# Softmax minus one-hot labels over the rows of a logits tensor

A Trainium2 kernel in Tile, and a series of changes to it. Each change is traced through the code, then its result is given.

The 8192 rows are handled as 64 row tiles of 128 partitions by 8192 columns, which rotate through six places in `X` (three slots of two rows, 192 KiB per partition). `nc.sync` loads the tiles, VectorE takes the negated maximum, the reciprocal of the sum and the subtraction of the one-hot, and ScalarE runs the exponential with its sum, scales by the reciprocal and issues the stores. A setup stage turns the labels through TensorE into one column per row tile and places a 16-bit column index in PSUM, using the last place of `X` as its source. Everything runs in one critical section whose order comes from hand-counted semaphores: `got` and `put` per place for the row DMAs, and one counter per row parity for each compute step. Ten rounds of six rows run in hardware loops on VectorE and ScalarE, and the last four rows are written out after them.

## The reference

~~~python
import numpy as np
def setup_inputs():
    batch, seq_len, vocab = 8, 1024, 8192
    logits = np.random.randn(batch, seq_len, vocab).astype(np.float32)
    labels = np.random.randint(0, vocab, (batch, seq_len)).astype(np.int32)
    return {
        "logits": logits,
        "labels": labels,
    }
def reference(logits: np.ndarray, labels: np.ndarray) -> np.ndarray:
    logits_max = np.max(logits, axis=-1, keepdims=True)
    exp_logits = np.exp(logits - logits_max)
    softmax = exp_logits / np.sum(exp_logits, axis=-1, keepdims=True)
    batch, seq_len, vocab = logits.shape
    one_hot = np.zeros_like(logits)
    batch_idx = np.arange(batch)[:, None]
    seq_idx = np.arange(seq_len)[None, :]
    one_hot[batch_idx, seq_idx, labels] = 1.0
    return (softmax - one_hot).astype(np.float32)
import numpy as _np_drawn
_drawn = setup_inputs
def setup_inputs():
    _np_drawn.random.seed(115843249)
    return _drawn()
~~~

## The kernel

This version passes the check below.

~~~python
from contextlib import ExitStack
import concourse.bass as bass
import concourse.tile as tile
from concourse import mybir
from concourse._compat import with_exitstack
P = 128
G = 2
SLOTS = 3
R = SLOTS * G
LAST = 4
@with_exitstack
def kernel_body(
    ctx: ExitStack,
    tc: tile.TileContext,
    logits: bass.AP,
    labels: bass.AP,
    out: bass.AP,
):
    nc = tc.nc
    fp32 = mybir.dt.float32
    i32 = mybir.dt.int32
    i16 = mybir.dt.int16
    Act = mybir.ActivationFunctionType
    Alu = mybir.AluOpType
    x_nv = logits.flatten_outer_dims()
    o_nv = out.flatten_outer_dims()
    N, V = x_nv.shape
    T = N // P
    B = T // G
    lab_bp = labels.rearrange("a b -> (a b)").rearrange("(b q) -> b q", q=G * P)
    x_b = x_nv.rearrange("(b p j) v -> b p j v", p=P, j=G)
    o_b = o_nv.rearrange("(b p j) v -> b p j v", p=P, j=G)
    const = ctx.enter_context(tc.tile_pool(name="const", bufs=1))
    psum = ctx.enter_context(tc.tile_pool(name="psum", bufs=1, space=bass.MemoryType.PSUM))
    X = const.tile([P, SLOTS, G, V], fp32)
    lab_raw = const.tile([B, G * P], labels.dtype)
    lab_f = const.tile([B, G, P], fp32)
    ident = const.tile([B, B], fp32)
    lab = const.tile([P, G, B], fp32)
    m, s, r = (const.tile([P, T], fp32, name=n) for n in ("m", "s", "r"))
    iota = psum.tile([P, V], i16)
    lab_ps = iota[:].bitcast(fp32)[:, :T].rearrange("p (j b) -> p j b", j=G)
    with tc.tile_critical():
        sem = tc.alloc_semaphore
        got = [[sem(f"got{i}{q}") for q in range(2)] for i in range(SLOTS)]
        put = [[sem(f"put{i}{q}") for q in range(2)] for i in range(SLOTS)]
        lab_got, dve, pe, pool = (sem(n) for n in ("lab_got", "dve", "pe", "pool"))
        count = {}
        def run(engine, waits, counter, method, **operands):
            for w in waits[:-1]:
                engine.wait_ge(*w)
            instruction = getattr(engine, method)(**operands)
            for w in waits[-1:]:
                instruction._wait_ge(*w)
            step = 16 if method == "dma_start" else 1
            instruction.then_inc(counter, step)
            count[counter.name] = count.get(counter.name, 0) + step
            return counter, count[counter.name]
        w_raw = run(nc.scalar, [], lab_got, "dma_start", out=lab_raw[:], in_=lab_bp)
        w = run(nc.gpsimd, [], pool, "memset", ap=ident[:], constant=0.0)
        w_ident = run(
            nc.gpsimd, [w], pool, "affine_select",
            out=ident[:], in_=ident[:], compare_op=Alu.not_equal, fill=1.0,
            base=0, pattern=[[-1, B]], channel_multiplier=1,
        )
        made = X[:, SLOTS - 1, G - 1, :].bitcast(i16)[:, :V]
        w_made = run(
            nc.gpsimd, [], pool, "iota", out=made, pattern=[[1, V]], base=0, channel_multiplier=0
        )
        step = mybir.dt.size(labels.dtype) // 4
        lab32 = lab_raw[:].bitcast(i32).rearrange("b (p j s) -> b j p s", j=G, s=step)
        w_lab = run(nc.vector, [w_raw], dve, "tensor_copy", out=lab_f[:], in_=lab32[:, :, :, 0])
        for j in range(G):
            w = run(
                nc.tensor, [w_ident, w_lab], pe, "transpose",
                out=lab_ps[:, j, :], in_=lab_f[:, j, :], identity=ident[:],
            )
        w_turned = run(nc.vector, [w], dve, "tensor_copy", out=lab[:], in_=lab_ps)
        w_iota = run(
            nc.vector, [w_turned, w_made], dve, "tensor_scalar",
            out=iota[:].bitcast(i32), in0=made.bitcast(i32), scalar1=0, scalar2=None, op0=Alu.bitwise_or,
        )
        def per_parity(name):
            return [sem(f"{name}{j}") for j in range(G)]
        max_of, exp_of, inv_of, scl_of, sub_of = map(per_parity, ("max", "exp", "inv", "scl", "sub"))
        def slot(k):
            return X[:, k // G, k % G, :]
        def column(a, k):
            return a[:, k : k + 1]
        def load(t):
            b, j = divmod(t, G)
            k = t % R
            after = [(put[k // G][q], t // R * 16) for q in range(G)] if t >= R else []
            after = after[j : j + 1] or [w_iota] * (t == R - 1)
            run(nc.sync, after, got[k // G][j], "dma_start", out=slot(k), in_=x_b[b, :, j, :])
        def row_max(k, n):
            run(
                nc.vector, [(got[k // G][k % G], n)], max_of[k % G], "tensor_reduce",
                out=column(m, k), in_=slot(k), axis=mybir.AxisListType.X, op=Alu.max, negate=True,
            )
        def row_exp(k, n):
            run(
                nc.scalar, [(max_of[k % G], n)], exp_of[k % G], "activation", out=slot(k),
                in_=slot(k), func=Act.Exp, bias=column(m, k), scale=1.0, accum_out=column(s, k),
            )
        def invert(k, n):
            run(
                nc.vector, [(exp_of[k % G], n)], inv_of[k % G], "reciprocal",
                out=column(r, k), in_=column(s, k),
            )
        def row_scale(k, n, c=slice(0, V)):
            run(
                nc.scalar, [(inv_of[k % G], n)], scl_of[k % G], "activation", out=slot(k)[:, c],
                in_=slot(k)[:, c], func=Act.Copy, bias=0.0, scale=column(r, k),
            )
        def subtract(k, n, label, c=slice(0, V)):
            run(
                nc.vector, [(scl_of[k % G], n)], sub_of[k % G], "scalar_tensor_tensor",
                out=slot(k)[:, c], in0=iota[:, c], scalar=label, in1=slot(k)[:, c],
                op0=Alu.is_equal, op1=Alu.subtract, reverse1=True,
            )
        def store(k, n, target, c=slice(0, V)):
            run(
                nc.scalar, [(sub_of[k % G], n)], put[k // G][k % G], "dma_start",
                out=target[:, c], in_=slot(k)[:, c],
            )
        def counter(engine, first):
            reg = engine.alloc_register(f"from{first}")
            engine.reg_mov(reg, first)
            return reg
        ROUNDS = T // R
        for t in range(T):
            load(t)
        row_max(0, 16)
        row_exp(0, 1)
        done = [counter(nc.vector, q + 1) for q in range(SLOTS)]
        landed = counter(nc.vector, 16)
        with nc.vector.Fori(0, ROUNDS * SLOTS, SLOTS) as b:
            for k in range(R):
                invert(k, done[k // G])
                if k == R - 1:
                    nc.vector.reg_add(landed, landed, 16)
                row_max((k + 1) % R, landed)
                subtract(k, done[k // G], lab[:, k % G, bass.ds(b + k // G, 1)])
            for reg in done:
                nc.vector.reg_add(reg, reg, SLOTS)
        done = [counter(nc.scalar, q + 1) for q in range(SLOTS)]
        with nc.scalar.Fori(0, ROUNDS * SLOTS, SLOTS) as b:
            for k in range(R):
                row_scale(k, done[k // G])
                if k == R - 1:
                    for reg in done[: SLOTS - 1]:
                        nc.scalar.reg_add(reg, reg, SLOTS)
                row_exp((k + 1) % R, done[(k + 1) % R // G])
                target = o_b[bass.ds(b + k // G, 1), :, k % G, :]
                store(k, done[k // G], target.rearrange("o p v -> (o p) v"))
            nc.scalar.reg_add(done[-1], done[-1], SLOTS)
        for t in range(ROUNDS * R, T - 1):
            k, n = t % R, t // G + 1
            invert(k, n)
            row_max(k + 1, 16 * (ROUNDS + 1))
            row_scale(k, n)
            row_exp(k + 1, n + k % G)
            subtract(k, n, lab[:, t % G, t // G : t // G + 1])
            store(k, n, o_b[t // G, :, t % G, :])
        k, n = (T - 1) % R, B
        invert(k, n)
        for q in range(4):
            c = slice(q * V // 4, (q + 1) * V // 4)
            row_scale(k, n, c)
            subtract(k, n + q, lab[:, G - 1, B - 1 : B], c)
        half = V // 2
        store(k, n + 1, o_b[B - 1, :, G - 1, :], slice(0, half))
        store(k, n + 3, o_b[B - 1, :, G - 1, :], slice(half, V))
        stored = {}
        for t in range(T):
            stored[t % R] = stored.get(t % R, 0) + 16
        stored[k] += 16
        for q in sorted(range(R), key=lambda q: (q - k - 1) % R):
            nc.scalar.wait_ge(put[q // G][q % G], stored[q])
_INS = ['logits', 'labels']
_OUTS = [((8, 1024, 8192), 'float32')]
def kernel(**inputs):
    import numpy as _np
    import concourse.bacc as _bacc
    import concourse.tile as _tile
    from concourse import mybir as _mybir
    from concourse.bass_utils import run_bass_kernel_spmd as _run
    nc = _bacc.Bacc("TRN2", target_bir_lowering=False, num_devices=1)
    arrays, args = {}, []
    for name in _INS:
        a = _np.ascontiguousarray(inputs[name])
        if a.dtype.kind in "iu":
            a = a.astype(_np.int64)
        arrays[f"in_{name}_dram"] = a
        args.append(nc.dram_tensor(f"in_{name}_dram", a.shape, _mybir.dt.from_np(a.dtype), kind="ExternalInput").ap())
    for i, (shape, dtype) in enumerate(_OUTS):
        dt = _mybir.dt.from_np(_np.dtype(dtype))
        args.append(nc.dram_tensor(f"out_{i}_dram", shape, dt, kind="ExternalOutput").ap())
    with _tile.TileContext(nc) as tc:
        kernel_body(tc, *args)
    r = _run(nc, [arrays], core_ids=[0])
    got = tuple(r.results[0][f"out_{i}_dram"] for i in range(len(_OUTS)))
    return got[0]
~~~

## The check

Each version is built for the chip and then run in the instruction-level simulator with its race detector on. The run must end, and the outputs must be finite and agree with the reference within bounds. A version can fail by a data race (a PSUM bank conflict among them), a semaphore race, a deadlock, NaN or inf, wrong values, a read of memory that it has not written, or a refusal by the build. The simulator fills memory that was never written with NaN and refuses most reads of bytes that still belong to an earlier tile. Tile gives a tile its slot at its first write; tiles of one tag take their slots in the order in which the code first writes them, while other ready work may be reordered; a deadlock over slots is found when the kernel is built.

## Change 1, to the kernel above

~~~diff
--- before.py
+++ after.py
@@ -30,9 +30,11 @@
     lab_bp = labels.rearrange("a b -> (a b)").rearrange("(b q) -> b q", q=G * P)
     x_b = x_nv.rearrange("(b p j) v -> b p j v", p=P, j=G)
     o_b = o_nv.rearrange("(b p j) v -> b p j v", p=P, j=G)
+    X_at = -(-nc.sbuf_base // 32) * 32
+    X = ctx.enter_context(nc.sbuf_tensor("X", [P, SLOTS, G, V], fp32))
+    row_0 = nc.alloc_sbuf_tensor_at("row_0", [P, V], fp32, offset=X_at)
     const = ctx.enter_context(tc.tile_pool(name="const", bufs=1))
     psum = ctx.enter_context(tc.tile_pool(name="psum", bufs=1, space=bass.MemoryType.PSUM))
-    X = const.tile([P, SLOTS, G, V], fp32)
     lab_raw = const.tile([B, G * P], labels.dtype)
     lab_f = const.tile([B, G, P], fp32)
     ident = const.tile([B, B], fp32)
@@ -40,9 +42,12 @@
     m, s, r = (const.tile([P, T], fp32, name=n) for n in ("m", "s", "r"))
     iota = psum.tile([P, V], i16)
     lab_ps = iota[:].bitcast(fp32)[:, :T].rearrange("p (j b) -> p j b", j=G)
-    with tc.tile_critical():
-        sem = tc.alloc_semaphore
-        got = [[sem(f"got{i}{q}") for q in range(2)] for i in range(SLOTS)]
+    sem = tc.alloc_semaphore
+    got = [[sem(f"got{i}{q}") for q in range(2)] for i in range(SLOTS)]
+    first = nc.scalar.dma_start(out=row_0[:], in_=x_b[0, :, 0, :])
+    first.then_inc(got[0][0], 16)
+    tc.no_tile_sem_insts.add(first.ins.name)
+    with tc.tile_critical() as section:
         put = [[sem(f"put{i}{q}") for q in range(2)] for i in range(SLOTS)]
         lab_got, dve, pe, pool = (sem(n) for n in ("lab_got", "dve", "pe", "pool"))
         count = {}
@@ -56,7 +61,7 @@
             instruction.then_inc(counter, step)
             count[counter.name] = count.get(counter.name, 0) + step
             return counter, count[counter.name]
-        w_raw = run(nc.scalar, [], lab_got, "dma_start", out=lab_raw[:], in_=lab_bp)
+        w_raw = run(nc.sync, [], lab_got, "dma_start", out=lab_raw[:], in_=lab_bp)
         w = run(nc.gpsimd, [], pool, "memset", ap=ident[:], constant=0.0)
         w_ident = run(
             nc.gpsimd, [w], pool, "affine_select",
@@ -129,7 +134,7 @@
             engine.reg_mov(reg, first)
             return reg
         ROUNDS = T // R
-        for t in range(T):
+        for t in range(1, T):
             load(t)
         row_max(0, 16)
         row_exp(0, 1)
@@ -176,8 +181,15 @@
         for t in range(T):
             stored[t % R] = stored.get(t % R, 0) + 16
         stored[k] += 16
-        for q in sorted(range(R), key=lambda q: (q - k - 1) % R):
+        for q in sorted(range(R), key=lambda q: (q - k - 1) % R)[:-1]:
             nc.scalar.wait_ge(put[q // G][q % G], stored[q])
+    last = nc.gpsimd.alloc_register("last")
+    for step in (nc.gpsimd.reg_mov(last, stored[k]), nc.gpsimd.wait_ge(put[k // G][k % G], last)):
+        tc.add_manual_dep(
+            getattr(step, "ins", step), section.name,
+            mybir.DependencyInfo(mybir.DependencyClass.NoSync, mybir.DependencyReason.DATA),
+            reason="the last row's store ends the program",
+        )
 _INS = ['logits', 'labels']
 _OUTS = [((8, 1024, 8192), 'float32')]
 def kernel(**inputs):
~~~

The change places `X` by hand with `row_0` over its start, loads row 0 from `nc.scalar` before the critical section, moves the label load to `nc.sync`, and moves one final wait to `nc.gpsimd` after the section. Two things are to be checked: whether `first` fills exactly the bytes of `slot(0)` and is ordered before their use by `got[0][0]`, and whether the program's end waits for every store.

`row_0` is `[P, V]` in fp32, 32 KiB per partition, and `slot(0)` is `X[:, 0, 0, :]`, the first 32 KiB of `X`. `first` brings `x_b[0, :, 0, :]` there and adds 16 to `got[0][0]`. The loop now starts at row 1, so nothing else counts on `got[0][0]` before `load(6)`. `row_max(0, 16)` waits for the full 16, which the Trainium skill's page "DMA: Bandwidth & Descriptors" gives as the sign that all data has landed. Bytes and order agree, but `row_0` and `X` are two allocations, and no instruction ahead of `row_max(0, 16)` writes slot 0 under the name `X`.

At the end `nc.scalar` waits for places 4, 5, 0, 1 and 2, and `nc.gpsimd` waits for `put[1][1]` at 192. Every store is covered.

The `tensor_reduce` of `row_max(0, 16)` reads `slot(0)` through `X` while those bytes belong to `row_0`, their writer. The simulator refuses such a read. A chip knows only addresses and would find row 0 there.

Verdict: it reads memory that it has not written, or goes out of bounds.

Result: the version read memory that it had not written, or went out of bounds.

~~~text
RuntimeError: Attempt to read data for sbuf tensor X (id: 6) accessed memory that's potentially conflicting with
  - row_0_55 (line 35, id: 7)
~~~

## Change 2, to the kernel above

This one passes the check and is taken as given; some later changes start from it.

~~~diff
--- before.py
+++ after.py
@@ -40,7 +40,7 @@
     m, s, r = (const.tile([P, T], fp32, name=n) for n in ("m", "s", "r"))
     iota = psum.tile([P, V], i16)
     lab_ps = iota[:].bitcast(fp32)[:, :T].rearrange("p (j b) -> p j b", j=G)
-    with tc.tile_critical():
+    with tc.tile_critical() as section:
         sem = tc.alloc_semaphore
         got = [[sem(f"got{i}{q}") for q in range(2)] for i in range(SLOTS)]
         put = [[sem(f"put{i}{q}") for q in range(2)] for i in range(SLOTS)]
@@ -176,8 +176,15 @@
         for t in range(T):
             stored[t % R] = stored.get(t % R, 0) + 16
         stored[k] += 16
-        for q in sorted(range(R), key=lambda q: (q - k - 1) % R):
+        for q in sorted(range(R), key=lambda q: (q - k - 1) % R)[:-1]:
             nc.scalar.wait_ge(put[q // G][q % G], stored[q])
+    last = nc.gpsimd.alloc_register("last")
+    for step in (nc.gpsimd.reg_mov(last, stored[k]), nc.gpsimd.wait_ge(put[k // G][k % G], last)):
+        tc.add_manual_dep(
+            getattr(step, "ins", step), section.name,
+            mybir.DependencyInfo(mybir.DependencyClass.NoSync, mybir.DependencyReason.DATA),
+            reason="the last row's store ends the program",
+        )
 _INS = ['logits', 'labels']
 _OUTS = [((8, 1024, 8192), 'float32')]
 def kernel(**inputs):
~~~

## Change 3, on top of change 2

This one passes the check and is taken as given; a later change starts from it.

~~~diff
--- before.py
+++ after.py
@@ -30,9 +30,11 @@
     lab_bp = labels.rearrange("a b -> (a b)").rearrange("(b q) -> b q", q=G * P)
     x_b = x_nv.rearrange("(b p j) v -> b p j v", p=P, j=G)
     o_b = o_nv.rearrange("(b p j) v -> b p j v", p=P, j=G)
+    X_at = -(-nc.sbuf_base // 32) * 32
+    X = ctx.enter_context(nc.sbuf_tensor("X", [P, SLOTS, G, V], fp32))
+    row_0 = nc.alloc_sbuf_tensor_at("row_0", [P, V], fp32, offset=X_at)
     const = ctx.enter_context(tc.tile_pool(name="const", bufs=1))
     psum = ctx.enter_context(tc.tile_pool(name="psum", bufs=1, space=bass.MemoryType.PSUM))
-    X = const.tile([P, SLOTS, G, V], fp32)
     lab_raw = const.tile([B, G * P], labels.dtype)
     lab_f = const.tile([B, G, P], fp32)
     ident = const.tile([B, B], fp32)
@@ -183,7 +185,7 @@
         tc.add_manual_dep(
             getattr(step, "ins", step), section.name,
             mybir.DependencyInfo(mybir.DependencyClass.NoSync, mybir.DependencyReason.DATA),
-            reason="the last row's store ends the program",
+            reason="the store of the last row ends the program",
         )
 _INS = ['logits', 'labels']
 _OUTS = [((8, 1024, 8192), 'float32')]
~~~

## Change 4, to the kernel above

~~~diff
--- before.py
+++ after.py
@@ -7,6 +7,7 @@
 G = 2
 SLOTS = 3
 R = SLOTS * G
+WIDE = [False for b in range(32)]
 LAST = 4
 @with_exitstack
 def kernel_body(
@@ -91,8 +92,15 @@
             b, j = divmod(t, G)
             k = t % R
             after = [(put[k // G][q], t // R * 16) for q in range(G)] if t >= R else []
-            after = after[j : j + 1] or [w_iota] * (t == R - 1)
-            run(nc.sync, after, got[k // G][j], "dma_start", out=slot(k), in_=x_b[b, :, j, :])
+            if WIDE[b] and j == 0:
+                after = after or [w_iota] * (b == SLOTS - 1)
+                run(nc.sync, after, got[k // G][0], "dma_start", out=X[:, k // G], in_=x_b[b])
+                nc.sync.sem_inc(got[k // G][1], 16)
+            elif not WIDE[b]:
+                run(
+                    nc.sync, after[j : j + 1], got[k // G][j], "dma_start",
+                    out=slot(k), in_=x_b[b, :, j, :],
+                )
         def row_max(k, n):
             run(
                 nc.vector, [(got[k // G][k % G], n)], max_of[k % G], "tensor_reduce",
~~~

The change adds a table `WIDE`, False for every `b`, and rewrites `load` with a branch for one transfer per row pair and a branch for single rows. Two things are to be checked: whether the load of row `R - 1` starts only after `w_iota` has read `made`, and whether each load with `t >= R` waits for the `put` count of the slot that it refills.

`made` is the first 16 KiB of `X[:, SLOTS - 1, G - 1, :]`, which is `slot(5)`. Pool's `iota` writes it, and VectorE's `tensor_scalar` reads it after `w_turned` and `w_made`, giving `w_iota`. `load(5)` has `b = 2`, `j = 1`, and `WIDE[2]` is False, so it takes the `elif`. There `after` is empty because `t < R`, and `after[j : j + 1]` is empty too. The term `[w_iota]` now stands only in the `WIDE[b]` branch, which no `b` enters, so `load(5)` is issued with no wait.

For `t >= R` the slice `after[j : j + 1]` still picks `put[k // G][j]` at `t // R * 16`, the count of the place being refilled. That place holds.

The five loads ahead of `load(5)` carry no waits either, so `nc.sync` issues all six at once. The write of row 5 into `slot(5)` and the `iota` write of the same bytes have no semaphore between them. On a chip row 5 can be overwritten with indices, or logits can be copied into the column index in PSUM. This is a race of two writes.

Verdict: it fails with a data race.

Result: the version failed with a data race.

~~~text
RaceCondition: Single-core race (core 0)
WRITE(X_61) without proper synchronization with prior op WRITE(X_61) which is Pool instruction #8, but this WRITE is only synchronized with Pool instructions through #4. The current op is SDMA packets on HWDGE queue of SP (qSPDynamicHW) engines 0,1,2,3,4,5,6,7,8,9,10,11,12,13,14,15 (#5 on engine 0).
Prior Instruction I-77 :  PL Iota out=[dt.int16@X_61_set+81920:[[98304, 128], [1, 8192]]] pattern=[[1, 8192]] base=0 channel_multiplier=0  update:S[pool]++1
Current Instruction I-91 :  SP DMACopy out=[dt.float32@X_61_set+40960:[[49152, 128], [1, 8192]]] in=[dt.float32@in_logits_dram_set+4202496:[[16384, 128], [1, 8192]]] queue=qSPDynamicHW mode=Copy oob_is_err=True cce_op=AluOpType.bypass single_packet=False ant_dge_precooked=True  update:S[got21]+=16
~~~

## Change 5, on top of change 2

~~~diff
--- before.py
+++ after.py
@@ -129,7 +129,7 @@
             engine.reg_mov(reg, first)
             return reg
         ROUNDS = T // R
-        for t in range(T):
+        for t in range(1, T):
             load(t)
         row_max(0, 16)
         row_exp(0, 1)
@@ -183,7 +183,7 @@
         tc.add_manual_dep(
             getattr(step, "ins", step), section.name,
             mybir.DependencyInfo(mybir.DependencyClass.NoSync, mybir.DependencyReason.DATA),
-            reason="the last row's store ends the program",
+            reason="the store of the last row ends the program",
         )
 _INS = ['logits', 'labels']
 _OUTS = [((8, 1024, 8192), 'float32')]
~~~

The change starts the loop of `load(t)` calls at row 1 instead of row 0 and rewords a reason string. Two things are to be checked: whether `slot(0)` holds row 0 of the logits when `row_max(0, 16)` reads it, and whether `got[0][0]` reaches each count that `row_max` waits for exactly when the matching row has landed.

`row_max(0, 16)` reads `slot(0)` and waits for `got[0][0]` at 16. With `range(1, T)` no `load(0)` is issued, so nothing brings row 0. The first instruction that raises `got[0][0]` is `load(6)`, the next row with `t % R == 0`.

`load(6)` waits for `put[0][0]` at `6 // 6 * 16` = 16. Only the store of row 0 gives those 16, and `nc.scalar` issues it inside its loop, after `row_exp(0, 1)`. `row_exp(0, 1)` waits for `max_of[0]` at 1, which `row_max(0, 16)` alone can give first. The counts after that would be off as well: the ten loads 6 to 60 bring `got[0][0]` to 160, while `landed` reaches 176. The first wait blocks before that matters.

So loads 1 to 5 go out, and then `nc.sync` stands at `load(6)` with `put[0][0]` at 0, ScalarE at `row_exp(0, 1)` with `max_of[0]` at 0, and VectorE at `row_max(0, 16)` with `got[0][0]` at 0. Each waits for the next, and the circle is closed.

Verdict: it deadlocks.

Result: the version deadlocked.

~~~text
DeadlockException: Deadlock detected!
simulate(): machine quiescent with 8 timeline(s) still parked — deadlock:
  Core 0: SP waits for ACT, ACT waits for DVE, DVE waits for SP.
  The program has branches, so an instruction said to be still to come may never run.
  Core 0: SP is stuck at I-91 (DMACopy, kernel.py:52): put00 (Sem106) is 0 and must be >= 16. ACT I-194 (DMACopy, kernel.py:52) would add 16, but comes 11 instructions after I-150, where ACT is stuck; 1 more instruction would add to it.
  Core 0: ACT is stuck at I-150 (Activation, kernel.py:52): max0 (Sem116) is 0 and must be >= 1. DVE I-149 (TensorReduce, kernel.py:52) would add 1, but DVE is stuck at it; 4 more instructions would add to it.
[cut]
~~~

## Change 6, to the kernel above

~~~diff
--- before.py
+++ after.py
@@ -7,6 +7,7 @@
 G = 2
 SLOTS = 3
 R = SLOTS * G
+WIDE = [0 < b < SLOTS for b in range(32)]
 LAST = 4
 @with_exitstack
 def kernel_body(
@@ -91,8 +92,15 @@
             b, j = divmod(t, G)
             k = t % R
             after = [(put[k // G][q], t // R * 16) for q in range(G)] if t >= R else []
-            after = after[j : j + 1] or [w_iota] * (t == R - 1)
-            run(nc.sync, after, got[k // G][j], "dma_start", out=slot(k), in_=x_b[b, :, j, :])
+            if WIDE[b] and j == 0:
+                after = after or [w_iota] * (b == SLOTS - 1)
+                run(nc.sync, after, got[k // G][0], "dma_start", out=X[:, k // G], in_=x_b[b])
+                nc.sync.sem_inc(got[k // G][1], 16)
+            elif not WIDE[b]:
+                run(
+                    nc.sync, after[j : j + 1], got[k // G][j], "dma_start",
+                    out=slot(k), in_=x_b[b, :, j, :],
+                )
         def row_max(k, n):
             run(
                 nc.vector, [(got[k // G][k % G], n)], max_of[k % G], "tensor_reduce",
@@ -162,7 +170,13 @@
             row_scale(k, n)
             row_exp(k + 1, n + k % G)
             subtract(k, n, lab[:, t % G, t // G : t // G + 1])
-            store(k, n, o_b[t // G, :, t % G, :])
+            if t == T - 3:
+                run(
+                    nc.scalar, [(sub_of[1], n)], put[k // G][1], "dma_start",
+                    out=o_b[t // G], in_=X[:, k // G],
+                )
+            elif t == T - 2:
+                store(k, n, o_b[t // G, :, t % G, :])
         k, n = (T - 1) % R, B
         invert(k, n)
         for q in range(4):
@@ -176,6 +190,7 @@
         for t in range(T):
             stored[t % R] = stored.get(t % R, 0) + 16
         stored[k] += 16
+        stored[k - G - 1] -= 16
         for q in sorted(range(R), key=lambda q: (q - k - 1) % R):
             nc.scalar.wait_ge(put[q // G][q % G], stored[q])
 _INS = ['logits', 'labels']
~~~

The change loads the row pairs of blocks 1 and 2 with one transfer each, raising the second `got` by `sem_inc`, and stores block `T // G - 2` with one transfer. Two things are to be checked: whether each odd row's `row_max` runs only after its pair's transfer has completed, and whether the joint store follows both rows' `subtract` and matches the counts in `stored`.

`load(2)` fills `X[:, 1]` and counts 16 on `got[1][0]`; `sem_inc` then raises `got[1][1]` without waiting for data. `load(4)` does the same for `X[:, 2]`, after `w_iota`, since the pair covers `made`. Rows 3 and 5 issue nothing. In VectorE's loop `row_max(2)` waits for `got[1][0]` at 16 and stands ahead of `row_max(3)`, and `row_max(4)` waits for `got[2][0]` ahead of `row_max(5)`. The Trainium skill's page "PSUM — Partial Sum Buffer" states that VectorE's queue is strict FIFO, so each odd row's maximum comes after its pair's full count. `load(9)` and `load(11)` lift the odd counts to 32 as `landed` expects.

The joint store is issued at `t = 61` with `n = 31` and reads `X[:, 0]`, rows 60 and 61. It waits for `sub_of[1]` at 31, the subtraction of row 61. Row 60's subtraction stands earlier in the same queue, with a reciprocal and a maximum between them. Row 60 has no store of its own, so `put[0][0]` ends at 160, and `stored[0]` is 176 - 16 = 160. `put[0][1]` reaches its 176 with the joint store.

Verdict: it passes the check.

Result: the version passed the check.

## Change 7, on top of change 2

~~~diff
--- before.py
+++ after.py
@@ -56,7 +56,7 @@
             instruction.then_inc(counter, step)
             count[counter.name] = count.get(counter.name, 0) + step
             return counter, count[counter.name]
-        w_raw = run(nc.scalar, [], lab_got, "dma_start", out=lab_raw[:], in_=lab_bp)
+        w_raw = run(nc.sync, [], lab_got, "dma_start", out=lab_raw[:], in_=lab_bp)
         w = run(nc.gpsimd, [], pool, "memset", ap=ident[:], constant=0.0)
         w_ident = run(
             nc.gpsimd, [w], pool, "affine_select",
@@ -183,7 +183,7 @@
         tc.add_manual_dep(
             getattr(step, "ins", step), section.name,
             mybir.DependencyInfo(mybir.DependencyClass.NoSync, mybir.DependencyReason.DATA),
-            reason="the last row's store ends the program",
+            reason="the store of the last row ends the program",
         )
 _INS = ['logits', 'labels']
 _OUTS = [((8, 1024, 8192), 'float32')]
~~~

The change issues the label load into `lab_raw` from `nc.sync` instead of `nc.scalar` and rewords a reason string. Two things are to be checked: whether the copy into `lab_f` still waits until `lab_got` shows the whole label transfer landed, and whether the label load stands on `nc.sync` ahead of every wait that depends on it, the one on `w_iota` included.

`run(nc.sync, [], lab_got, "dma_start", ...)` adds 16 to `lab_got` and returns `(lab_got, 16)` as `w_raw`. No other instruction raises `lab_got`. The `tensor_copy` into `lab_f` carries `[w_raw]`, so it reads `lab_raw` only at the full count of that one transfer. The wait names a semaphore and no queue, so the engine that issues the transfer does not alter what it shows.

The label load is the first instruction on `nc.sync` in the section and has no wait. Behind it come loads 0 to 4, also without waits, and then `load(5)`, the first to wait, for `w_iota`, which is `dve` at 3. That count needs `w_made` from Pool and `w_turned` at 2, which needs both transposes on `pe`, which need `w_ident` from Pool and `w_lab` at 1, which needs `lab_got`. All of these run on VectorE, TensorE and Pool, and the only link to `nc.sync` is the label load already issued ahead of `load(5)`. No circle forms. `nc.scalar` now begins with `row_exp(0, 1)`, which waits on `max_of[0]` alone.

Verdict: it passes the check.

Result: the version passed the check.

## Change 8, on top of change 3

~~~diff
--- before.py
+++ after.py
@@ -42,9 +42,12 @@
     m, s, r = (const.tile([P, T], fp32, name=n) for n in ("m", "s", "r"))
     iota = psum.tile([P, V], i16)
     lab_ps = iota[:].bitcast(fp32)[:, :T].rearrange("p (j b) -> p j b", j=G)
+    sem = tc.alloc_semaphore
+    got = [[sem(f"got{i}{q}") for q in range(2)] for i in range(SLOTS)]
+    first = nc.scalar.dma_start(out=row_0[:], in_=x_b[0, :, 0, :])
+    first.then_inc(got[0][0], 16)
+    tc.no_tile_sem_insts.add(first.ins.name)
     with tc.tile_critical() as section:
-        sem = tc.alloc_semaphore
-        got = [[sem(f"got{i}{q}") for q in range(2)] for i in range(SLOTS)]
         put = [[sem(f"put{i}{q}") for q in range(2)] for i in range(SLOTS)]
         lab_got, dve, pe, pool = (sem(n) for n in ("lab_got", "dve", "pe", "pool"))
         count = {}
@@ -58,7 +61,7 @@
             instruction.then_inc(counter, step)
             count[counter.name] = count.get(counter.name, 0) + step
             return counter, count[counter.name]
-        w_raw = run(nc.scalar, [], lab_got, "dma_start", out=lab_raw[:], in_=lab_bp)
+        w_raw = run(nc.sync, [], lab_got, "dma_start", out=lab_raw[:], in_=lab_bp)
         w = run(nc.gpsimd, [], pool, "memset", ap=ident[:], constant=0.0)
         w_ident = run(
             nc.gpsimd, [w], pool, "affine_select",
@@ -185,7 +188,7 @@
         tc.add_manual_dep(
             getattr(step, "ins", step), section.name,
             mybir.DependencyInfo(mybir.DependencyClass.NoSync, mybir.DependencyReason.DATA),
-            reason="the store of the last row ends the program",
+            reason="the last row's store ends the program",
         )
 _INS = ['logits', 'labels']
 _OUTS = [((8, 1024, 8192), 'float32')]
~~~

The change issues a load of row 0 into `row_0` from `nc.scalar` before the critical section, counted on `got[0][0]`, and moves the label load to `nc.sync`. Two things are to be checked: whether no transfer is still writing `slot(0)` once `row_max(0, 16)` and `row_exp(0, 1)` use it, and whether each later count awaited on `got[0][0]` stands for the row meant.

`first` writes row 0 into `row_0`, over `slot(0)`, from the queue of `nc.scalar`, and counts on `got[0][0]`. The loop is still `for t in range(T):`, so `load(0)` writes the same row into `slot(0)` from `nc.sync`. For `t = 0` the list `after` is empty and `t == R - 1` is false, so `load(0)` waits on nothing, `got[0][0]` included. The Trainium skill's page "DMA: Bandwidth & Descriptors" states that only a wait on the first transfer's completion count orders a later one behind it. Two transfers thus write the same bytes unordered. `row_max(0, 16)` can pass on a mix of both counts, and `row_exp(0, 1)` can then rewrite the place in situ while the other transfer still lands logits on it.

Row 0 now brings `got[0][0]` to 32, and `load(6)` brings it to 48. `landed` is 32 when `row_max` turns to row 6, so that wait is met by row 0's two transfers. This is a second fault.

The first is met earlier: the write of `load(0)` into `X` conflicts with the write into `row_0` as soon as it is issued.

Verdict: it fails with a data race.

Result: the version failed with a data race.

~~~text
RaceCondition: Single-core race (core 0)
WRITE(X) without proper synchronization with prior op WRITE(row_0_55) that updates got00 to 16, but this WRITE only waited on got00 >= 0. Both are SDMA packets (numbered per (queue, engine) ring, over the whole run, in the order their producers registered them): prior is packets on HWDGE queue of Activation (qActDynamicHW) engines 0,1,2,3,4,5,6,7,8,9,10,11,12,13,14,15 (#0 on engine 0); current is packets on HWDGE queue of SP (qSPDynamicHW) engines 0,1,2,3,4,5,6,7,8,9,10,11,12,13,14,15 (#1 on engine 0): different DMA queues, and nothing but a waited semaphore orders packets across queues. Remed [cut]
[cut]
~~~
